# A change to a kernel

A Trainium2 kernel in raw Bass. Each change is traced through the code before it is run; then its result is given, and at the end why.

## The inputs

From the reference program:

~~~python
D_MODEL = 2048
BATCH = 1
SEQ = 256
DEPTH = 2
D_MIX = D_MODEL
HEAD_DIM = 128
N_HEADS_A = 8
N_HEADS_B = 8
D_A = N_HEADS_A * HEAD_DIM
D_B = N_HEADS_B * HEAD_DIM
IDX_HEADS = 16
IDX_DIM = 64
TOPK_MAX = 256
Q_BLOCK = 128
RET_CHUNK = 128
N_BUCKETS = 32
MAX_EXACT = 16
MAX_DISTANCE = 128
ROPE_BASE = 10000.0
EPS = 1e-6
IN_SIZES = (D_A, HEAD_DIM, HEAD_DIM, D_A, IDX_HEADS * IDX_DIM, IDX_DIM, IDX_HEADS, D_B, D_B, D_B, D_B)
N_IN = 2 * D_A + 2 * HEAD_DIM + IDX_HEADS * IDX_DIM + IDX_DIM + IDX_HEADS + 4 * D_B
DEPTH_2 = 1
PLE_DIM = 256
D_CONV = D_MODEL // 2
CONV_K = 3
D_REC = D_MODEL // 2
HG_HEAD_DIM = 128
HG_HEADS = D_REC // HG_HEAD_DIM
HG_VDIM = D_REC // HG_HEADS
CHUNK = 64
LB_FLOOR = 1e-30
IN_SPLITS = [D_CONV, D_CONV, D_CONV, D_CONV,
             D_REC, D_REC, D_REC, D_REC,
             D_MODEL, D_MODEL]
IN_COLS = sum(IN_SPLITS)
_drawn_inputs = setup_inputs
def setup_inputs(seed=0):
    out = dict(first_inputs(seed))
    for name, value in second_inputs(seed + 1).items():
        if name != "x":
            out[name + "_2"] = value
    return out
def setup_inputs(seed=0):
    import zlib
    import numpy as np
    out = dict(_drawn_inputs(seed))
    spreads = {}
    factors = {'q_norm_gain': 8.0,
     'k_norm_gain': 8.0,
     'ret_norm_gain': 4.968,
     'norm_mix_g_2': 4.236,
     'hg_norm_g_2': 64.0,
     'ple_norm_g_2': 64.0,
     'final_norm_g_2': 7.743,
     'p_2': 8.0,
     'w_ple_gate_2': 8.0,
     'w_ple_proj_2': 8.0}
    for name, (base, spread) in spreads.items():
        noise = np.random.default_rng([zlib.crc32(name.encode()), seed]).standard_normal(out[name].shape)
        drawn = base * np.exp(spread * noise) if base else spread * noise
        out[name] = __import__('jax').numpy.asarray(drawn.astype(out[name].dtype))
    for name, factor in factors.items():
        out[name] = (out[name] * factor).astype(out[name].dtype)
    return out
~~~

## The kernel

This version passes the check below. Parts that the changes do not touch are left out, as marked.

~~~python
from contextlib import ExitStack, contextmanager
import math
import numpy as np
import concourse.bass as bass
from concourse import mybir
F32 = mybir.dt.float32
F32R = mybir.dt.float32r
I32 = mybir.dt.int32
U8 = mybir.dt.uint8
ALU = mybir.AluOpType
ACT = mybir.ActivationFunctionType
AX = mybir.AxisListType.X
ds = bass.ds
P = 128
D = 2048
S = 256
M = S // P
KT = D // P
DEPTH = 2
HD = 128
NH = 8
# ... lines 22 to 26 left out
EPS = 1e-6
SCALE = HD ** -0.5
CH = 512
# ... lines 30 to 45 left out
C_MASK = C_ID + P
C_INV = C_MASK + 2 * P
C_QG = C_INV + HD // 2
C_KG = C_QG + M * NH
# ... lines 50 to 56 stand in the diff
               ("lb_param_2", 8), ("ret_norm_gain", 16), ("q_norm_gain", 2), ("k_norm_gain", 2)):
    V2[_n] = (_at, _k)
    _at += _k
NV2 = _at
LEVELS = 7
RAW = 4
SPL = 4
def constants():
# ... lines 65 to 72 left out
    for m in range(M):
        t = (m * P + r)[:, None]
        k[:, C_QG + m * NH:C_QG + (m + 1) * NH] = np.exp(lg[None, :] * t)
        k[:, C_KG + m * NH:C_KG + (m + 1) * NH] = np.exp(-lg[None, :] * t) * SCALE
# ... lines 77 to 88 stand in the diff
        self.eng, self.sem, self.n, self.i, self.per, self.base = eng, sem, start, None, 0, 0
    def wait(self, more=1):
        self.n += more
        self.eng.wait_ge(self.sem, self.n + self.base if self.i is None else self.i * self.per + (self.base + self.n))
    def skip(self, n):
        self.n += n
    def rest(self, n):
        self.eng.wait_ge(self.sem, self.n + n)
@contextmanager
def loop(eng, turns, per):
    with eng.Fori(0, turns) as i:
        for s, n in per.items():
            s.i, s.per, s.base, s.n = i, n, s.n, 0
        yield i
        for s, n in per.items():
            assert s.n == n, (s.sem, s.n, n)
            s.i, s.n, s.base = None, s.base + turns * n, 0
def bc(ap, n):
    return ap.unsqueeze(len(ap.shape)).broadcast_to([*ap.shape, n])
def build(nc, x, c, positions, rel_bias, norm_gain, w_mod, b_mod, w_in, q_norm_gain, k_norm_gain, ret_norm_gain,
# ... lines 109 to 111 left out
    with ctx:
        def sb(name, shape, dt=F32):
            return ctx.enter_context(nc.sbuf_tensor(name, shape, dt))
        def sem(name):
            return ctx.enter_context(nc.semaphore(name))
        xres = sb("xres", [P, M, D])
        ht_hi = sb("ht_hi", [P, KT, S], F32R)
        ht_lo = sb("ht_lo", [P, KT, S], F32R)
        proj = sb("proj", [P, M, 8192])
        raw = sb("raw", [P, RAW, 4, CH])
        w_hi = sb("w_hi", [P, SPL, 2, CH], F32R)
# ... lines 123 to 129 stand in the diff
        lbc = sb("lbc", [P, 3 * NH])
        cs = proj[:, 1, N_IN + 384:N_IN + 640].rearrange("p (a m d) -> p a m d", a=2, m=M)
        xn = sb("xn", [P, 2, M, P])
        ktile = proj[:, 0, N_IN:N_IN + S]
        mb = proj[:, 1, N_IN:N_IN + 384]
        st = sb("st", [P, 64])
# ... lines 136 to 140 left out
        eps = kst[:, C_EPS:C_EPS + 1]
        ones = kst[:, C_MASK + P:C_MASK + P + 1]
        ones128 = kst[:, C_MASK + P:C_MASK + 2 * P]
# ... lines 144 to 160 left out
        bias = scr[:, 0:3072].rearrange("p (h k) -> p h k", h=NH)
# ... lines 162 to 174 left out
        wk = scr[:, 0:2048].rearrange("p (n t) -> p n t", t=S)
        wq = scr[:, 2048:4096].rearrange("p (n t) -> p n t", t=S)
        hq = scr[:, 4096:4352]
        hk = scr[:, 4352:4608]
        hs = scr[:, 4608:5120]
        hb = scr[:, 5120:5376]
        hat = scr[:, 5376:5632].rearrange("p (m t) -> p m t", m=M)
        hax = scr[:, 5632:5760]
        hy = scr[:, 5888:6144].rearrange("p (m d) -> p m d", m=M)
# ... lines 184 to 189 stand in the diff
        gates = nc.dram_tensor("gates", (DEPTH * KT, P), F32, kind="Internal").ap()
        s_const = sem("s_const")
        s_x = sem("s_x")
        s_vec = sem("s_vec")
# ... lines 194 to 204 left out
        dve_passed = sem("dve_passed")
        act_link = sem("act_link")
# ... lines 207 to 265 left out
        lbc_ready = sem("lbc_ready")
        hg_in = sem("hg_in")
        hg_turned = sem("hg_turned")
# ... lines 269 to 285 stand in the diff
        cv_u = sem("cv_u")
        cv_c = sem("cv_c")
        cv_y = sem("cv_y")
# ... lines 289 to 306 left out
        def two(j, col, n):
            return (wa2 if j < 2 else wb2)[:, 4 * (j % 2):4 * (j % 2) + 4, ds(col, n)]
        REC, GATES, CONV = 4096, 8192, 0
# ... lines 310 to 312 left out
        def _(sp):
            free = Seen(sp, raw_read)
            sp.dma_start(vcol[0:96, 0:P], b_mod.rearrange("l (k p) -> (l k) p", p=P)).then_inc(s_vec, 16)
            sp.dma_start(vcol[96:128, 0:P], norm_gain.rearrange("l (k p) -> (l k) p", p=P)).then_inc(s_vec, 16)
            for name, ap in (("c", c), ("norm_mix_g_2", norm_mix_g_2), ("hg_norm_g_2", hg_norm_g_2),
                             ("ple_norm_g_2", ple_norm_g_2), ("lb_param_2", lb_param_2),
                             ("ret_norm_gain", ret_norm_gain), ("q_norm_gain", q_norm_gain),
                             ("k_norm_gain", k_norm_gain)):
                o, k = V2[name]
                sp.dma_start(xn[o:o + k, 0, 0, :], ap.rearrange("l (k p) -> (l k) p", p=P)).then_inc(s_vec, 16)
# ... lines 323 to 329 stand in the diff
                    sp.dma_start(raw[:, j, 0:kts, 0:width], src(j, col, width)).then_inc(raw_landed[j], 16)
            for l in range(DEPTH):
                with loop(sp, 12, {free: 8}) as i:
                    pieces(full(wm[l]), i * CH, CH)
                if l == 0:
                    sp.dma_start(xres[:, :, :], x_rows).then_inc(s_x, 16)
            sp.wait_ge(gate_rows, 1)
            sp.dma_start(gates.rearrange("(l k) p -> k l p", l=DEPTH),
                         ttmp[0:KT, 0:DEPTH * P].rearrange("k (l p) -> k l p", l=DEPTH)).then_inc(gate_out, 16)
            sp.wait_ge(gate_out, 16)
# ... lines 340 to 354 left out
            for j in range(RAW):
                free.wait(2)
                sp.dma_start(raw[:, j, 0:2, :], wp2[:, :, j * CH:(j + 1) * CH]).then_inc(raw_landed[j], 16)
            sp.wait_ge(fin_ready, 2)
            sp.dma_start(out_rows, proj[:, :, 0:D]).then_inc(s_out, 16)
            sp.wait_ge(s_out, 16)
        @block.tensor
        def _(pe):
            pe.sem_inc(split_used, SPL)
            pe.sem_inc(turned, 2)
            pe.sem_inc(mod_summed, 2)
            pe.sem_inc(qi_turned, 2)
            pe.sem_inc(qn_turned, 2)
            pe.sem_inc(rqk_turned, 2)
            pe.sem_inc(hg_turned, 1)
            pe.sem_inc(cv_turned, 2)
# ... lines 371 to 378 stand in the diff
                            taken.wait()
# ... lines 380 to 398 stand in the diff
                with loop(pe, n, {t_in: 2, t_lo: 2}):
                    for b in range(2):
                        t_in.wait()
# ... lines 402 to 406 left out
            pe.wait_ge(s_const, 32)
            pe.transpose(tps[:, 0, 0:P], vcol[:, 0:P], ident)
            pe.transpose(tps[:, 0, P:P + NV2], xn[0:NV2, 0, 0, :], ident[0:NV2, 0:NV2]).then_inc(vec_turned, 1)
            m_sum, m_taken = Seen(pe, raw_read, 8), Seen(pe, mod_taken)
            for l in range(DEPTH):
                with loop(pe, 6, {m_sum: 16, m_taken: 2}):
                    for b in range(2):
                        m_sum.wait(8)
                        m_taken.wait()
                        for j in range(4):
                            for e in range(4):
                                mm = pe.matmul(tps[:, b, j:j + 1], macc[:, b, e, j * P:(j + 1) * P], ones,
                                               start=e == 0, stop=e == 3)
                        mm.then_inc(mod_summed, 1)
# ... lines 421 to 500 left out
            for l in range(DEPTH):
# ... lines 502 to 507 left out
                sparse_heads()
                retention()
                rt.rest(2)
# ... lines 511 to 548 stand in the diff
                    for b in range(2):
                        cin.wait()
                        cy.wait()
                        for m in range(M):
                            pe.transpose(tps[:, b, m * P:(m + 1) * P], xn[:, b, m, :], ident)
                            tr = pe.transpose(tps[:, b, S + m * P:S + (m + 1) * P], lgc[:, b, m, :], ident)
                        tr.then_inc(cv_turned, 1)
            lgc = scr[:, 3584:4096].rearrange("p (b m d) -> p b m d", b=2, m=M)
# ... lines 557 to 565 stand in the diff
            t_lo.rest(2)
            pe.wait_ge(cv_lo, 2 + 8)
            gemm(4, chunk_halves(1), 4)
# ... lines 569 to 578 left out
        def _(act):
            act.sem_inc(acc_taken, 2)
            act.sem_inc(mod_taken, 2)
            act.sem_inc(ret_taken, 2)
# ... lines 583 to 588 left out
            slot_free = Seen(act, split_used)
            results = Seen(act, split_used, SPL)
            t_out = Seen(act, turned, 2)
            def link(ins):
# ... lines 593 to 599 stand in the diff
                    evac(g, b)
                def body(t, first):
                    for x in range(nh):
                        j = x // halves % RAW
                        if x % halves == 0:
                            landed[j].wait(16)
                        slot_free.wait()
                        act.activation(w_hi[:, x % SPL, :, 0:width],
                                       raw[:, j, 2 * (x % halves):2 * (x % halves) + 2, 0:width],
                                       ACT.Copy).then_inc(hi_ready, 1)
# ... lines 610 to 618 stand in the diff
                if evac:
                    take(turns * gb - 1, (turns * gb - 1) % 2)
                else:
                    results.skip(turns * nh)
# ... lines 623 to 635 left out
            def row_sums(n_x):
                for m in range(M):
                    act.activation(proj[:, m, 0:D], xres[:, m, :], ACT.Square, accum_out=st[:, m:m + 1])\
                       .then_inc(act_link, 1)
                linked.wait(2)
                act.activation(st[:, 2:4], st[:, 0:2], ACT.Sqrt, bias=eps, scale=1.0 / D).then_inc(root_ready, 1)
# ... lines 642 to 646 left out
            act.activation(cs[:, 0, :, :], ang_n, ACT.Sin, bias=kst[:, C_HPI:C_HPI + 1]).then_inc(rot_done, 1)
            act.wait_ge(lb_stats, 1)
            act.activation(lb_t[:, 1, :], lb_t[:, 0, :], ACT.Exp).then_inc(lb_exp, 1)
# ... lines 650 to 662 left out
            def to_proj(width=CH, col0=0, func=ACT.Copy, base=0):
                def evac(g, b):
# ... lines 665 to 667 left out
            for l in range(DEPTH):
# ... lines 669 to 687 left out
                with loop(act, 4, {qtn: 2, dr: 4}):
                    qtn.wait(2)
                    act.activation(qt, tps[:, 0, :].rearrange("p (b t) -> p b t", b=2), ACT.Copy).then_inc(qit_ready, 1)
                    for b in range(2):
                        for e in range(2):
                            dr.wait()
                            act.activation(sps[:, e, 0:384], sps[:, e, 0:384], ACT.Relu).then_inc(relu_ready, 1)
                with loop(act, 4, {qnt: 2, mx: 2, pbt: 2}):
# ... lines 696 to 699 left out
                    for b in range(2):
                        mx.wait()
                        act.activation(lg[:, b, 0:P], lg[:, b, 0:P], ACT.Exp, bias=st[:, 44 + 2 * b:45 + 2 * b],
                                       accum_out=st[:, 48 + 2 * b:49 + 2 * b])
                        act.activation(lg[:, b, P:384], lg[:, b, P:384], ACT.Exp, bias=st[:, 45 + 2 * b:46 + 2 * b],
                                       accum_out=st[:, 49 + 2 * b:50 + 2 * b]).then_inc(probs_ready, 1)
                    for b in range(2):
                        pbt.wait()
                        act.activation(pt[:, b, :], tps[:, b, 0:384], ACT.Copy).then_inc(pt_ready, 1)
                with loop(act, 4, {rqt_t: 2, rout: 2, rvar: 1}) as i:
# ... lines 710 to 713 left out
                    for b in range(2):
                        rout.wait()
                        for m in range(M):
                            r = act.activation(ro[:, b, m, :], sps[:, b, m * P:(m + 1) * P], ACT.Copy,
                                               scale=kst[:, ds(C_QG + m * NH + 2 * i + b, 1)])
                        r.then_inc(ret_taken, 1)
                    rvar.wait()
                    act.activation(st[:, 0:4], mv[:, :, 1], ACT.Sqrt, bias=eps).then_inc(ret_root, 1)
                turn(NH // 2)
                turn(NH // 2, kt0=NH, scale=v2("ret_norm_gain", l * NH, NH))
                act.dma_start(proj[:, 0, 0:D], gates[l * KT:(l + 1) * KT, :].rearrange("k p -> (k p)")
                              .partition_broadcast(P)).then_inc(gate_bc, 16)
                split(2, 16, 8)
# ... lines 727 to 734 stand in the diff
                    def evac(g, b):
# ... lines 736 to 765 stand in the diff
            act.wait_ge(cv_hi, 1)
            with loop(act, 4, {cvt: 2, cvc: 2}) as i:
                for b in range(2):
                    cvt.wait()
                    act.activation(ut[:, b, 2:258], tps[:, b, 0:S], ACT.Copy).then_inc(cv_u, 1)
                for b in range(2):
                    cvc.wait()
                    act.activation(ht_hi[:, ds(2 * i + b, 1), :].rearrange("p a t -> p (a t)"), ct[:, b, :],
                                   ACT.Copy).then_inc(cv_hi, 1)
# ... lines 775 to 787 left out
            for m in range(M):
                act.activation(proj[:, m, 0:D], xres[:, m, :], ACT.Square, accum_out=st[:, m:m + 1]).then_inc(act_link, 1)
            linked.wait(2)
            act.activation(st[:, 2:4], st[:, 0:2], ACT.Sqrt, bias=eps, scale=1.0 / D).then_inc(root_ready, 1)
        @block.vector
        def _(dve):
            dve.sem_inc(raw_read, 8)
            dve.sem_inc(turn_lo, 2)
            dve.sem_inc(dots_used, 2)
            dve.sem_inc(y_ready, 2)
            dve.sem_inc(logits_ready, 2)
            dve.sem_inc(yb_ready, 2)
            dve.sem_inc(hg_y, 1)
            dve.sem_inc(cv_y, 2)
            dve.sem_inc(cv_lo, 2)
            linked = Seen(dve, dve_link)
            def link(ins):
                ins.then_inc(dve_link, 1)
                linked.wait()
# ... lines 807 to 813 stand in the diff
                    evac(g, b)
                def body(t, first):
                    for x in range(nh):
                        j = x // halves % RAW
                        hi.wait()
                        inc = 2 // halves
                        dve.tensor_tensor(w_lo[:, x % SPL, :, 0:width],
                                          raw[:, j, 2 * (x % halves):2 * (x % halves) + 2, 0:width],
                                          w_hi[:, x % SPL, :, 0:width].bitcast(F32), ALU.subtract).then_inc(raw_read, 1)
# ... lines 823 to 831 stand in the diff
                        body(i + 1, False)
                if evac:
                    take(turns * gb - 1, (turns * gb - 1) % 2)
                else:
                    results.skip(turns * nh)
            owners = {}
            def turn(n, kt0=0, scale=None, bias=None):
                per = {t_hi: 2}
# ... lines 840 to 843 left out
                with loop(dve, n, per) as i:
                    for b in range(2):
# ... lines 846 to 854 left out
                        elif scale is not None:
                            r = dve.scalar_tensor_tensor(o, tps[:, b, 0:S], scale[:, ds(2 * i + b, 1)], h,
                                                         ALU.mult, ALU.subtract)
                        else:
                            r = dve.tensor_tensor(o, tps[:, b, 0:S], h, ALU.subtract)
# ... lines 860 to 866 stand in the diff
                r = dve.tensor_scalar(ang[:, m, :], kst[:, C_INV:C_INV + HD // 2], pcol[:, m:m + 1], None, ALU.mult)
            link(r)
            big = 1.5 * 2 ** 23
            link(dve.tensor_scalar(ang_n, ang, 1.0 / (2 * math.pi), big, ALU.mult, ALU.add))
# ... lines 871 to 888 left out
            with loop(dve, NB, {}) as i:
                dve.tensor_tensor(onehot[:, ds(i, 1), :].rearrange("p a k -> p (a k)"), bucket,
                                  kst[:, ds(C_B + i, 1)].broadcast_to([P, 384]), ALU.is_equal).then_inc(onehot_ready, 1)
            dve.wait_ge(vec_ready, 1)
            lp = v2("lb_param_2", 0, NH)
            dve.tensor_tensor(lb_t[:, 0, :], lp, lp, ALU.subtract).then_inc(lb_stats, 1)
# ... lines 895 to 904 left out
            for l in range(DEPTH):
                per = {m_free: 2, m_prev: 16}
                per.update({s: 32 for s in m_land})
                with loop(dve, 6, per):
                    for b in range(2):
                        m_free.wait()
                        for j in range(RAW):
                            m_land[j].wait(16)
                            for u in range(2):
                                m_prev.wait()
                                for e in (2 * u, 2 * u + 1):
                                    kt = 4 * j + e
# ... lines 917 to 936 left out
            for l in range(DEPTH):
# ... lines 938 to 995 left out
                with loop(dve, 4, {rsr: 2, rtk: 2, rrt: 1, linked: 3}) as i:
# ... lines 997 to 1007 left out
                    dve.sem_inc(dve_passed, 1)
# ... lines 1009 to 1024 left out
                def gated(g, b):
                    xfree.wait()
                    dve.tensor_tensor(proj[:, 1, b * 1024:(b + 1) * 1024].rearrange("p (m n) -> p m n", m=M),
                                      acc[:, b, :, :],
                                      proj[:, 0, ds(g * CH, CH)].unsqueeze(1).broadcast_to([P, M, CH]),
                                      ALU.mult).then_inc(acc_taken, 1)
                owners[gated] = {xfree: 2}
                split(2, 16, 8, evac=gated)
# ... lines 1033 to 1089 stand in the diff
            with loop(dve, 4, {cuu: 2, chh: 2, cll: 2, linked: 6}) as i:
                for b in range(2):
                    cll.wait()
                    cuu.wait()
# ... lines 1094 to 1099 left out
                    dve.tensor_tensor(ct[:, b, :], ct[:, b, :], tps[:, b, S:2 * S], ALU.mult).then_inc(cv_y, 1)
                for b in range(2):
                    chh.wait()
                    at = ds(2 * i + b, 1)
                    dve.tensor_tensor(ht_lo[:, at, :].rearrange("p a t -> p (a t)"), ct[:, b, :],
                                      ht_hi[:, at, :].rearrange("p a t -> p (a t)").bitcast(F32),
                                      ALU.subtract).then_inc(cv_lo, 1)
# ... lines 1107 to 1112 left out
            def add_x(g, b):
                xs = xres[:, :, ds(g * CH, CH)]
                dve.tensor_tensor(xs, acc[:, b, :, :], xs, ALU.add).then_inc(acc_taken, 1)
# ... lines 1116 to 1124 left out
            dve.tensor_tensor(xres[:, :, :], xres[:, :, :], proj[:, :, 0:D], ALU.add).then_inc(x_ready, 1)
# ... lines 1126 to 1132 left out
        def _(pool):
            pool.sem_inc(x_ready, 2)
            linked = Seen(pool, pool_link)
            def link(ins):
                ins.then_inc(pool_link, 1)
                linked.wait()
# ... lines 1139 to 1170 left out
            for l in range(DEPTH):
# ... lines 1172 to 1193 left out
                with loop(pool, 4, {qnf: 2, lbf: 2}) as i:
                    for b in range(2):
                        h = 2 * i + b
                        qnf.wait()
                        pool.tensor_tensor(xn[:, b, :, :], proj[:, :, ds(QA + h * HD, HD)],
                                           rs9[:, :, ds(h, 1)].broadcast_to([P, M, HD]), ALU.mult).then_inc(qn_ready, 1)
                        lbf.wait()
                        pool.tensor_tensor(lb_s[:, b, :], bias[:, ds(h, 1), :].rearrange("p a k -> p (a k)"), mb,
                                           ALU.add).then_inc(lb_ready, 1)
# ... lines 1203 to 1207 left out
                with loop(pool, 4, {rqf: 2, linked: 2, rdone: 2}) as i:
                    for b in range(2):
# ... lines 1210 to 1217 left out
                        pool.tensor_tensor(rqk[:, b, :, :, half:HD], t4[2], t4[3], ALU.add).then_inc(rot_done, 1)
# ... lines 1219 to 1222 left out
                for g in range(4):
                    accs.wait()
                    b = g % 2
                    t = xres[:, :, g * CH:(g + 1) * CH]
                    pool.tensor_tensor(t, t, proj[:, 1, b * 1024:(b + 1) * 1024].rearrange("p (m n) -> p m n", m=M),
# ... lines 1228 to 1243 stand in the diff
            lgc = scr[:, 3584:4096].rearrange("p (b m d) -> p b m d", b=2, m=M)
            with loop(pool, 4, {cvf: 2}) as i:
                for b in range(2):
                    k = 2 * i + b
# ... lines 1248 to 1263 left out
def kernel(**inputs):
# ... lines 1265 to 1268 left out
    consts, levels = constants()
# ... lines 1270 to 1276 left out
~~~

## The check

Each version is built for the chip and then run in the instruction-level simulator with its race detector on. The run must end, and the outputs must be finite and agree with the reference within bounds. A version can fail by a data race, a semaphore race, a deadlock, NaN or inf, wrong values, a read of memory that it has not written, or a refusal by the build. The simulator fills memory that was never written with NaN and refuses most reads of bytes that still belong to an earlier tile. The race detector takes semaphore waits and drains, with what follows from them, as order. Queue order serves between TensorE's matmuls and transposes, except in the row-tile case below; on another engine it does not order a compute instruction's write after an earlier compute instruction's read, whatever the distance. It also counts as data races, when nothing orders them, two engines on one PSUM bank and 32-partition quadrant, reads included; two matmuls from different row tiles of one tiling mode into one bank and quadrant; and two Pool instructions in which different Q7 cores both read or both write the same 16 partitions, the cores being counted from each operand's start partition. A wait on an engine's compute instruction covers its earlier compute instructions. Most reads of SBUF or PSUM bytes last written under another tensor's name are refused, padding included.

## Change 1, to the kernel above

~~~diff
--- before.py
+++ after.py
@@ -50,7 +50,8 @@
 C_B = C_KG + M * NH
 C_EPS = C_B + NB
 C_HPI = C_EPS + 1
-C_N = C_HPI + 1
+C_PW = C_HPI + 1
+C_N = C_PW + 2
 V1 = {"b_mod": (0, 96), "norm_gain": (96, 32)}
 V2, _at = {}, 0
 for _n, _k in (("c", 16), ("norm_mix_g_2", 16), ("hg_norm_g_2", 8), ("ple_norm_g_2", 16), ("conv_w_2", 24),
@@ -77,12 +78,13 @@
     k[:, C_B:C_B + NB] = np.arange(NB)
     k[:, C_EPS] = EPS
     k[:, C_HPI] = math.pi / 2
-    lv = np.zeros((P, LEVELS + 1, P), np.float32)
+    k[:, C_PW:C_PW + 2] = -0.5
+    lv = np.zeros((P, 5, P), np.float32)
     for n in range(LEVELS):
         b = 64 >> n
-        lv[:, n] = ((r[:, None] // (2 * b) == r[None, :] // (2 * b)) & (r[:, None] // b % 2 == 0)
-                    & (r[None, :] // b % 2 == 1))
-    lv[:, LEVELS] = np.eye(P)
+        lv[:, max(n - 3, 0)] += ((r[:, None] // (2 * b) == r[None, :] // (2 * b)) & (r[:, None] // b % 2 == 0)
+                                 & (r[None, :] // b % 2 == 1))
+    lv[:, 4] = np.eye(P)
     return k, lv
 class Seen:
     def __init__(self, eng, sem, start=0):
@@ -123,7 +125,7 @@
         w_lo = sb("w_lo", [P, SPL, 2, CH], F32R)
         scr = sb("scr", [P, 6144])
         kst = sb("kst", [P, C_N])
-        lvm = sb("lvm", [P, LEVELS + 1, P], U8)
+        lvm = sb("lvm", [P, 5, P], U8)
         vcol = sb("vcol", [P, P + NV2])
         modc = sb("modc", [P, DEPTH * 48])
         acol = sb("acol", [P, DEPTH * KT])
@@ -184,6 +186,12 @@
         cg2 = scr[:, 0:2048].rearrange("p (m n) -> p m n", m=M)
         ut = scr[:, 2048:2048 + 2 * 258].rearrange("p (b t) -> p b t", b=2)
         ct = scr[:, 2560 + 8:2560 + 8 + 512].rearrange("p (b t) -> p b t", b=2)
+        def level_views(dst, src):
+            for n in range(LEVELS):
+                h = 64 >> n
+                dv, sv = (a.rearrange("p (n two t) -> p n two t", two=2, t=h) for a in (dst[:, n, :], src))
+                yield (n, (dv[:, :, 0, :], sv[:, :, 0, :]), (dv[:, :, 1, :], sv[:, :, 1, :]),
+                       sv[:, :, 0, h - 1:h].broadcast_to([P, S // (2 * h), h]))
         acc = ctx.enter_context(nc.psum_tensor("acc", [P, 2, M, CH], F32))
         tps = ctx.enter_context(nc.psum_tensor("tps", [P, 2, CH], F32))
         sps = ctx.enter_context(nc.psum_tensor("sps", [P, 2, CH], F32))
@@ -269,17 +277,18 @@
         hg_sig = sem("hg_sig")
         hg_f = sem("hg_f")
         hg_ln = sem("hg_ln")
-        hg_d = sem("hg_d")
         hg_w = sem("hg_w")
-        hg_wq = sem("hg_wq")
-        hg_wk = sem("hg_wk")
+        hg_b = sem("hg_b")
+        hg_d1 = sem("hg_d1")
+        hg_d2 = sem("hg_d2")
+        hg_x1 = sem("hg_x1")
+        hg_x2 = sem("hg_x2")
+        hg_rstd = sem("hg_rstd")
         hg_a = sem("hg_a")
         hg_at = sem("hg_at")
-        hg_ax = sem("hg_ax")
         hg_axr = sem("hg_axr")
         hg_o = sem("hg_o")
         hg_ss = sem("hg_ss")
-        hg_root = sem("hg_root")
         hg_y = sem("hg_y")
         cv_in = sem("cv_in")
         cv_turned = sem("cv_turned")
@@ -323,7 +332,7 @@
             o, k = V2["conv_w_2"]
             sp.dma_start(xn[o:o + k, 0, 0, :], conv_w_2[0].rearrange("t (k p) -> (t k) p", p=P)).then_inc(s_vec, 16)
             sp.dma_start(kst[:, :], consts).then_inc(s_const, 16)
-            sp.dma_start(scr[:, 3072:4096], levels.rearrange("p n t -> p (n t)")).then_inc(s_const, 16)
+            sp.dma_start(scr[:, 3072:3712], levels.rearrange("p n t -> p (n t)")).then_inc(s_const, 16)
             def pieces(src, col, n, width=CH, kts=4):
                 for j in range(RAW):
                     free.wait(2)
@@ -371,8 +380,8 @@
             lo = Seen(pe, raw_read, 8 + 8 * 12 * DEPTH)
             taken = Seen(pe, acc_taken)
             t_in, t_lo = Seen(pe, turn_in), Seen(pe, turn_lo)
-            def gemm(turns, halves, group, width=CH):
-                def body():
+            def gemm(turns, halves, group, width=CH, side=None, side_per=None):
+                def body(t, first):
                     for x, (slot, kts) in enumerate(halves):
                         buf = x // group % 2
                         if x % group == 0:
@@ -380,19 +389,26 @@
                         lo.wait()
                         for u, kt in enumerate(kts):
                             for m in range(M):
-                                hi_m, lo_m = (t[:, kt, m * P:(m + 1) * P] for t in (ht_hi, ht_lo))
-                                first, last = x % group == 0 and u == 0, x % group == group - 1 and u == len(kts) - 1
+                                hi_m, lo_m = (a[:, kt, m * P:(m + 1) * P] for a in (ht_hi, ht_lo))
+                                start, stop = x % group == 0 and u == 0, x % group == group - 1 and u == len(kts) - 1
                                 o = acc[:, buf, m, 0:width]
-                                pe.matmul(o, hi_m, w_hi[:, slot, u, 0:width], start=first, stop=False)
+                                pe.matmul(o, hi_m, w_hi[:, slot, u, 0:width], start=start, stop=False)
                                 pe.matmul(o, hi_m, w_lo[:, slot, u, 0:width], start=False, stop=False)
-                                mm = pe.matmul(o, lo_m, w_hi[:, slot, u, 0:width], start=False, stop=last)
+                                mm = pe.matmul(o, lo_m, w_hi[:, slot, u, 0:width], start=False, stop=stop)
                         mm.then_inc(split_used, 1)
+                        if side:
+                            side(t, x, first)
                 taken.rest(2)
-                if turns == 1:
-                    body()
+                per = {taken: len(halves) // group, lo: len(halves)}
+                if side:
+                    body(0, True)
+                    with loop(pe, turns - 1, {**per, **side_per}) as i:
+                        body(i + 1, False)
+                elif turns == 1:
+                    body(0, True)
                 else:
-                    with loop(pe, turns, {taken: len(halves) // group, lo: len(halves)}):
-                        body()
+                    with loop(pe, turns, per) as i:
+                        body(i, False)
             def chunk_halves(n):
                 return [(h % SPL, (2 * h, 2 * h + 1)) for h in range(8)] * n
             def turn(n):
@@ -511,38 +527,44 @@
                 turn(KT // 2)
                 t_lo.rest(2)
                 gemm(2, chunk_halves(2), 8)
-            hin, hsig, hwq, hwk, hat_r, haxr, hyr = (Seen(pe, s) for s in (
-                hg_in, hg_sig, hg_wq, hg_wk, hg_at, hg_axr, hg_y))
-            def hgrn():
-                with loop(pe, NH, {hin: 1, hsig: 1, hwq: 1, hwk: 1, hat_r: 2, haxr: 1, hyr: 1}) as i:
+            hin, hx1, hx2, hat_r, haxr, hyr = (Seen(pe, s) for s in (hg_in, hg_x1, hg_x2, hg_at, hg_axr, hg_y))
+            def hgrn_out(g):
+                haxr.wait()
+                hat_r.wait()
+                v = [proj[:, m, ds(2048 + g * HD, HD)] for m in range(M)]
+                pe.matmul(tps[:, 1, S:S + P], hat[:, 0, :], v[0], start=True, stop=True)
+                pe.matmul(tps[:, 1, S + P:2 * S], hat[:, 1, :], v[1], start=True, stop=False)
+                pe.matmul(tps[:, 1, S + P:2 * S], hax, v[0], start=False, stop=True).then_inc(hg_o, 1)
+            def hgrn(t, x, first):
+                g, n = 2 * t + x // 8, x % 8
+                begin = first and x < 8
+                if n == 0:
                     hin.wait()
                     for b in range(2):
                         for m in range(M):
                             tr = pe.transpose(tps[:, 0, b * S + m * P:b * S + (m + 1) * P], xn[:, b, m, :], ident)
                     tr.then_inc(hg_turned, 1)
-                    hsig.wait()
-                    hwq.wait()
-                    hwk.wait()
-                    for r in range(2):
-                        if r == 1:
-                            hat_r.wait()
-                        for n in range(4 * r, 4 * r + 4):
-                            for m in range(M):
-                                rows = slice(m * P, (m + 1) * P)
-                                kk = wk[:, n, rows] if n < LEVELS else hk[:, rows]
-                                qq = wq[:, n, rows] if n < LEVELS else hq[:, rows]
-                                mm = pe.matmul(sps[:, n % 4 // 2, (n % 2 * 2 + m) * P:(n % 2 * 2 + m + 1) * P], kk, qq,
-                                               start=True, stop=True)
-                        mm.then_inc(hg_a, 1)
-                    pe.matmul(tps[:, 0, 0:P], wk[:, LEVELS, 0:P], wq[:, LEVELS, P:S], start=True,
-                              stop=True).then_inc(hg_ax, 1)
-                    haxr.wait()
-                    hat_r.wait()
+                if n == 3 and not begin:
+                    hgrn_out(g - 1)
+                if n == 7:
+                    hx1.wait()
+                    hx2.wait()
                     hyr.wait()
-                    v = [proj[:, m, ds(2048 + i * HD, HD)] for m in range(M)]
-                    pe.matmul(tps[:, 1, 0:P], hat[:, 0, :], v[0], start=True, stop=True)
-                    pe.matmul(tps[:, 1, P:S], hat[:, 1, :], v[1], start=True, stop=False)
-                    pe.matmul(tps[:, 1, P:S], hax, v[0], start=False, stop=True).then_inc(hg_o, 1)
+                    for m in range(M):
+                        c0 = m * P
+                        def score(lv, s0, t0, h, o):
+                            return pe.matmul(o, wk[:, lv, c0 + s0:c0 + s0 + h], wk[:, lv, c0 + t0:c0 + t0 + h],
+                                             start=True, stop=True)
+                        region = [sps[:, r // 2, (r % 2 * 2 + m) * P:(r % 2 * 2 + m + 1) * P] for r in range(4)]
+                        for r in range(4):
+                            score(3 + r, 0, 0, P, region[r])
+                        for lv in range(3):
+                            h = 64 >> lv
+                            for s0 in range(0, P, 2 * h):
+                                score(lv, s0, s0 + h, h, region[0][s0:s0 + h, s0 + h:s0 + 2 * h])
+                        pe.matmul(tps[:, 1, c0:c0 + P], hk[:, c0:c0 + P], hq[:, c0:c0 + P], start=True, stop=True)
+                    pe.matmul(tps[:, 0, 0:P], wk[:, LEVELS, 0:P], wk[:, LEVELS, P:S], start=True,
+                              stop=True).then_inc(hg_a, 1)
             cin, cy = Seen(pe, cv_in), Seen(pe, cv_y)
             def conv():
                 with loop(pe, 4, {cin: 2, cy: 2}):
@@ -557,9 +579,12 @@
             turn(KT // 2)
             t_lo.rest(2)
             for col, n in W2_PARTS:
-                gemm(n // 2, chunk_halves(2), 8)
                 if col == GATES:
-                    hgrn()
+                    gemm(n // 2, chunk_halves(2), 8, side=hgrn,
+                         side_per={s: 2 for s in (hin, hx1, hx2, hat_r, haxr, hyr)})
+                    hgrn_out(NH - 1)
+                else:
+                    gemm(n // 2, chunk_halves(2), 8)
             conv()
             cy.rest(2)
             turn(NH // 2)
@@ -593,7 +618,7 @@
                 ins.then_inc(act_link, 1)
                 linked.wait()
             linked = Seen(act, act_link)
-            def split(turns, nh, group, width=CH, halves=2, evac=None):
+            def split(turns, nh, group, width=CH, halves=2, evac=None, side=None, side_per=None):
                 gb = nh // group
                 def take(g, b):
                     results.wait(group)
@@ -610,9 +635,11 @@
                         if evac and x % group == min(3, group - 1) and not (first and x < group):
                             g = x // group - 1
                             take(t * gb + g, g % 2)
+                        if side:
+                            side(t, x, first)
                 body(0, True)
                 if turns > 1:
-                    per = {slot_free: nh, results: nh if evac else 0}
+                    per = {slot_free: nh, results: nh if evac else 0, **(side_per or {})}
                     per.update({s: 16 * nh // (RAW * halves) for s in landed})
                     with loop(act, turns - 1, per) as i:
                         body(i + 1, False)
@@ -727,8 +754,35 @@
             xr.wait(4)
             row_sums(2)
             turn(KT // 2, scale=v2("norm_mix_g_2", 0, KT))
-            hgt, hgf, hgd, hga, hgo = (Seen(act, s) for s in (hg_turned, hg_f, hg_d, hg_ax, hg_o))
+            hgt, hgf, hgd1, hgd2, hga, hgo = (Seen(act, s) for s in (hg_turned, hg_f, hg_d1, hg_d2, hg_a, hg_o))
             hgt.skip(1)
+            def hgrn_cross():
+                hga.wait()
+                act.activation(hax, tps[:, 0, 0:P], ACT.Copy).then_inc(hg_axr, 1)
+            def hgrn_squares():
+                hgo.wait()
+                for m in range(M):
+                    act.activation(hy[:, m, :], tps[:, 1, S + m * P:S + (m + 1) * P], ACT.Square,
+                                   accum_out=st[:, m:m + 1]).then_inc(hg_ss, 1)
+            def hgrn(t, x, first):
+                n = x % 8
+                begin = first and x < 8
+                if n == 0 and not begin:
+                    hgrn_cross()
+                if n == 2:
+                    hgt.wait()
+                    act.activation(hs[:, 0:S], tps[:, 0, S:2 * S], ACT.Sigmoid)
+                    act.activation(hk, tps[:, 0, S:2 * S], ACT.Sigmoid, scale=-1.0)
+                    act.activation(hq, tps[:, 0, 0:S], ACT.Copy).then_inc(hg_sig, 1)
+                if n == 3:
+                    hgf.wait()
+                    act.activation(hs, hs, ACT.Ln).then_inc(hg_ln, 1)
+                if n == 5:
+                    hgd1.wait()
+                    hgd2.wait()
+                    act.activation(wk, wk, ACT.Exp).then_inc(hg_w, 1)
+                if n == 6 and not begin:
+                    hgrn_squares()
             ngroups = 2 + DEPTH * (NCH + 1 + 4)
             for col, n in W2_PARTS:
                 if col == CONV:
@@ -736,30 +790,17 @@
                         act.activation(cg2[:, :, ds(g * CH, CH)], acc[:, b, :, :], ACT.Copy).then_inc(acc_taken, 1)
                 else:
                     evac = to_proj(func=ACT.Sigmoid if col == GATES else ACT.Copy, base=4096 if col == GATES else 0)
-                split(n // 2, 16, 8, evac=evac)
+                if col == GATES:
+                    split(n // 2, 16, 8, evac=evac, side=hgrn, side_per={s: 2 for s in (hgt, hgf, hgd1, hgd2, hga, hgo)})
+                    hgrn_cross()
+                    hgrn_squares()
+                else:
+                    split(n // 2, 16, 8, evac=evac)
                 ngroups += n
                 if col == REC:
                     act.wait_ge(acc_taken, ngroups)
                     act.activation(proj[:, :, 0:1024], proj[:, :, 0:1024], ACT.Silu).then_inc(ga_ready, 1)
                     act.activation(proj[:, :, 3072:4096], proj[:, :, 3072:4096], ACT.Silu).then_inc(ga_ready, 1)
-                if col == GATES:
-                    with loop(act, NH, {hgt: 1, hgf: 1, hgd: 1, hga: 1, hgo: 1, linked: 2}):
-                        hgt.wait()
-                        act.activation(hs[:, 0:S], tps[:, 0, S:2 * S], ACT.Sigmoid)
-                        act.activation(hk, tps[:, 0, S:2 * S], ACT.Sigmoid, scale=-1.0)
-                        act.activation(hq, tps[:, 0, 0:S], ACT.Copy).then_inc(hg_sig, 1)
-                        hgf.wait()
-                        act.activation(hs, hs, ACT.Ln).then_inc(hg_ln, 1)
-                        hgd.wait()
-                        act.activation(wk, wk, ACT.Exp).then_inc(hg_w, 1)
-                        hga.wait()
-                        act.activation(hax, tps[:, 0, 0:P], ACT.Copy).then_inc(hg_axr, 1)
-                        hgo.wait()
-                        for m in range(M):
-                            act.activation(hy[:, m, :], tps[:, 1, m * P:(m + 1) * P], ACT.Square,
-                                           accum_out=st[:, m:m + 1]).then_inc(act_link, 1)
-                        linked.wait(2)
-                        act.activation(st[:, 2:4], st[:, 0:2], ACT.Sqrt, bias=eps, scale=1.0 / HD).then_inc(hg_root, 1)
             act.wait_ge(acc_taken, ngroups)
             act.activation(proj[:, :, 2048:3072], proj[:, :, 2048:3072], ACT.Silu).then_inc(ga_ready, 1)
             cvt, cvc = Seen(act, cv_turned, 2), Seen(act, cv_y, 2)
@@ -807,7 +848,7 @@
             hi = Seen(dve, hi_ready)
             results = Seen(dve, split_used, SPL)
             t_hi, t_lo = Seen(dve, turn_hi), Seen(dve, turn_lo)
-            def split(turns, nh, group, width=CH, halves=2, evac=None):
+            def split(turns, nh, group, width=CH, halves=2, evac=None, side=None, side_per=None):
                 gb = nh // group
                 def take(g, b):
                     results.wait(group)
@@ -823,9 +864,11 @@
                         if evac and x % group == min(3, group - 1) and not (first and x < group):
                             g = x // group - 1
                             take(t * gb + g, g % 2)
+                        if side:
+                            side(t, x, first)
                 body(0, True)
                 if turns > 1:
-                    per = {hi: nh, results: nh if evac else 0}
+                    per = {hi: nh, results: nh if evac else 0, **(side_per or {})}
                     if evac in owners:
                         per.update(owners[evac])
                     with loop(dve, turns - 1, per) as i:
@@ -860,7 +903,7 @@
                         r.then_inc(turn_lo, 1)
             dve.wait_ge(s_pos, 48)
             dve.wait_ge(s_const, 32)
-            dve.tensor_copy(lvm[:, :, :], scr[:, 3072:4096].rearrange("p (n t) -> p n t", t=P))
+            dve.tensor_copy(lvm[:, :, :], scr[:, 3072:3712].rearrange("p (n t) -> p n t", t=P))
             dve.tensor_copy(prow, prow_i)
             link(dve.tensor_copy(pcol, pcol_i))
             for m in range(M):
@@ -1033,57 +1076,67 @@
                 accs.skip(4)
             row_scale()
             turn(KT // 2, scale=v2("norm_mix_g_2", 0, KT))
-            hatd = Seen(dve, hg_at)
-            hsg, hln, hwr, har, hrt = (Seen(dve, s) for s in (hg_sig, hg_ln, hg_w, hg_a, hg_root))
+            hsg, hln, hwr, har, hrt = (Seen(dve, s) for s in (hg_sig, hg_ln, hg_w, hg_a, hg_rstd))
+            bsc = hb.rearrange("p (m t) -> p m t", m=M)
+            lfs = hs[:, 0:S].rearrange("p (m t) -> p m t", m=M)
+            def hgrn_merge():
+                har.wait()
+                for r in range(5):
+                    dve.sem_inc(dve_passed, 1)
+                    src = (sps[:, r // 2, r % 2 * S:(r % 2 + 1) * S] if r < 4 else tps[:, 1, 0:S])\
+                        .rearrange("p (m t) -> p m t", m=M)
+                    o = dve.copy_predicated(hat, lvm[:, r, :].unsqueeze(1).broadcast_to([P, M, P]), src)
+                    if r < 4:
+                        link(o)
+                o.then_inc(hg_at, 1)
+            def hgrn_y(g):
+                hrt.wait()
+                for m in range(M):
+                    og = proj[:, m, ds(3072 + g * HD, HD)]
+                    r = dve.scalar_tensor_tensor(og, tps[:, 1, S + m * P:S + (m + 1) * P], st[:, 4 + m:5 + m], og,
+                                                 ALU.mult, ALU.mult)
+                r.then_inc(hg_y, 1)
+            def hgrn(t, x, first):
+                g, n = 2 * t + x // 8, x % 8
+                begin = first and x < 8
+                if n == 1 and not begin:
+                    hgrn_merge()
+                if n == 2:
+                    hsg.wait()
+                    one_lb, floor = lbc[:, ds(g, 1)], lbc[:, ds(NH + g, 1)]
+                    dve.tensor_scalar(hk, hk, one_lb, None, ALU.mult)
+                    link(dve.tensor_scalar(hb, hs[:, 0:S], one_lb, floor, ALU.mult, ALU.add))
+                    dve.tensor_scalar(hs[:, 0:S], hb, 2.0 ** -60, None, ALU.max)
+                    dve.tensor_scalar(hs[:, S:2 * S], hb, 2.0 ** -60, 2.0 ** 60, ALU.min, ALU.mult).then_inc(hg_f, 1)
+                if n == 4:
+                    hln.wait()
+                    link(dve.tensor_tensor(hs[:, 0:S], hs[:, 0:S], hs[:, S:2 * S], ALU.add))
+                    for m in range(M):
+                        r = dve.tensor_tensor_scan(bsc[:, m, :], ones128, lfs[:, m, :], 0.0, ALU.mult, ALU.add)
+                    r.then_inc(hg_b, 1)
+                    hbd.wait()
+                    for _, first_half, second, mid in level_views(wk, hb):
+                        dve.tensor_tensor(second[0], second[1], mid, ALU.subtract)
+                    dve.tensor_copy(wk[:, LEVELS, P:S], hb[:, P:S]).then_inc(hg_d2, 1)
+                if n == 6:
+                    hwr.wait()
+                    for _, first_half, second, mid in level_views(wk, hq):
+                        dve.tensor_tensor(second[0], second[0], second[1], ALU.mult)
+                    dve.tensor_tensor(wk[:, LEVELS, P:S], wk[:, LEVELS, P:S], hq[:, P:S], ALU.mult).then_inc(hg_x2, 1)
+                if n == 7 and not begin:
+                    hgrn_y(g - 1)
+            hbd = Seen(dve, hg_b)
             for col, n in W2_PARTS:
-                split(n // 2, 16, 8)
                 accs.skip(n)
                 if col == GATES:
                     gar.wait(2)
                     link(dve.memset(hat, 0.0))
-                    bsc = hb.rearrange("p (m t) -> p m t", m=M)
-                    lfs = hs[:, 0:S].rearrange("p (m t) -> p m t", m=M)
-                    with loop(dve, NH, {hsg: 1, hln: 1, hwr: 1, har: 2, hrt: 1, hatd: 2, linked: 10}) as i:
-                        hsg.wait()
-                        one_lb, floor = lbc[:, ds(i, 1)], lbc[:, ds(NH + i, 1)]
-                        dve.tensor_scalar(hk, hk, one_lb, None, ALU.mult)
-                        link(dve.tensor_scalar(hb, hs[:, 0:S], one_lb, floor, ALU.mult, ALU.add))
-                        dve.tensor_scalar(hs[:, 0:S], hb, 2.0 ** -60, None, ALU.max)
-                        dve.tensor_scalar(hs[:, S:2 * S], hb, 2.0 ** -60, 2.0 ** 60, ALU.min, ALU.mult).then_inc(hg_f, 1)
-                        hln.wait()
-                        link(dve.tensor_tensor(hs[:, 0:S], hs[:, 0:S], hs[:, S:2 * S], ALU.add))
-                        for m in range(M):
-                            r = dve.tensor_tensor_scan(bsc[:, m, :], ones128, lfs[:, m, :], 0.0, ALU.mult, ALU.add)
-                        link(r)
-                        for n in range(LEVELS):
-                            h = 64 >> n
-                            bv = hb.rearrange("p (n two t) -> p n two t", two=2, t=h)
-                            dv = wk[:, n, :].rearrange("p (n two t) -> p n two t", two=2, t=h)
-                            mid = bv[:, :, 0, h - 1:h].broadcast_to([P, S // (2 * h), h])
-                            dve.tensor_tensor(dv[:, :, 0, :], mid, bv[:, :, 0, :], ALU.subtract)
-                            dve.tensor_tensor(dv[:, :, 1, :], bv[:, :, 1, :], mid, ALU.subtract)
-                        dve.tensor_tensor(wk[:, LEVELS, 0:P], hb[:, P - 1:P].broadcast_to([P, P]), hb[:, 0:P], ALU.subtract)
-                        dve.tensor_copy(wk[:, LEVELS, P:S], hb[:, P:S]).then_inc(hg_d, 1)
-                        hwr.wait()
-                        dve.tensor_tensor(wq, wk, hq.unsqueeze(1).broadcast_to([P, LEVELS + 1, S]), ALU.mult)\
-                           .then_inc(hg_wq, 1)
-                        for r2 in range(2):
-                            har.wait()
-                            for n in range(4 * r2, 4 * r2 + 4):
-                                src = sps[:, n % 4 // 2, (n % 2) * S:(n % 2 + 1) * S].rearrange("p (m t) -> p m t", m=M)
-                                dve.sem_inc(dve_passed, 1)
-                                r = dve.copy_predicated(hat, lvm[:, n, :].unsqueeze(1).broadcast_to([P, M, P]), src)
-                                if n % 4 < 3:
-                                    link(r)
-                            r.then_inc(hg_at, 1)
-                            hatd.wait()
-                        hrt.wait()
-                        link(dve.reciprocal(st[:, 4:6], st[:, 2:4]))
-                        for m in range(M):
-                            g = proj[:, m, ds(3072 + i * HD, HD)]
-                            r = dve.scalar_tensor_tensor(g, tps[:, 1, m * P:(m + 1) * P], st[:, 4 + m:5 + m], g,
-                                                         ALU.mult, ALU.mult)
-                        r.then_inc(hg_y, 1)
+                    split(n // 2, 16, 8, side=hgrn,
+                          side_per={hsg: 2, hln: 2, hwr: 2, har: 2, hrt: 2, hbd: 2, linked: 12})
+                    hgrn_merge()
+                    hgrn_y(NH - 1)
+                else:
+                    split(n // 2, 16, 8)
             dve.memset(ut, 0.0).then_inc(cv_hi, 1)
             cuu, chh, cll = Seen(dve, cv_u), Seen(dve, cv_hi, 1), Seen(dve, cv_lo)
             cw = v2("conv_w_2", 0, 24)
@@ -1228,16 +1281,32 @@
                                        ALU.add).then_inc(x_ready, 1)
             rstd.wait()
             turn(KT // 2, x_tile)
-            hin = Seen(pool, hg_turned)
-            hwq = Seen(pool, hg_wq)
+            hin, hbr, hwr, hss = (Seen(pool, s) for s in (hg_turned, hg_b, hg_w, hg_ss))
             accs.skip(16)
             pool.wait_ge(ga_ready, 2 * DEPTH + 2)
-            with loop(pool, NH, {hin: 1, hwq: 1}) as i:
+            def hgrn_scale():
+                hss.wait(2)
+                link(pool.tensor_scalar(st[:, 2:4], st[:, 0:2], 1.0 / HD, EPS, ALU.mult, ALU.add))
+                pool.tensor_tensor(st[:, 4:6], st[:, 2:4], kst[:, C_PW:C_PW + 2], ALU.pow).then_inc(hg_rstd, 1)
+            def hgrn(g, first):
                 hin.wait()
-                pool.tensor_copy(xn[:, 0, :, :], proj[:, :, ds(i * HD, HD)])
-                pool.tensor_copy(xn[:, 1, :, :], proj[:, :, ds(1024 + i * HD, HD)]).then_inc(hg_in, 1)
-                hwq.wait()
-                pool.tensor_tensor(wk, wk, hk.unsqueeze(1).broadcast_to([P, LEVELS + 1, S]), ALU.mult).then_inc(hg_wk, 1)
+                pool.tensor_copy(xn[:, 0, :, :], proj[:, :, ds(g * HD, HD)])
+                pool.tensor_copy(xn[:, 1, :, :], proj[:, :, ds(1024 + g * HD, HD)]).then_inc(hg_in, 1)
+                hbr.wait()
+                for _, first_half, second, mid in level_views(wk, hb):
+                    pool.tensor_tensor(first_half[0], mid, first_half[1], ALU.subtract)
+                pool.tensor_tensor(wk[:, LEVELS, 0:P], hb[:, P - 1:P].broadcast_to([P, P]), hb[:, 0:P],
+                                   ALU.subtract).then_inc(hg_d1, 1)
+                hwr.wait()
+                for _, first_half, second, mid in level_views(wk, hk):
+                    pool.tensor_tensor(first_half[0], first_half[0], first_half[1], ALU.mult)
+                pool.tensor_tensor(wk[:, LEVELS, 0:P], wk[:, LEVELS, 0:P], hk[:, 0:P], ALU.mult).then_inc(hg_x1, 1)
+                if not first:
+                    hgrn_scale()
+            hgrn(0, True)
+            with loop(pool, NH - 1, {hin: 1, hbr: 1, hwr: 1, hss: 2, linked: 1}) as i:
+                hgrn(i + 1, False)
+            hgrn_scale()
             accs.skip(8)
             pool.wait_ge(ga_ready, 2 * DEPTH + 3)
             cvf = Seen(pool, cv_turned)
~~~

### Trace

1. The hunks, in order.
   - Constants: C_PW adds two columns of -0.5, and the masks become 5 planes.
   - Buffers: lvm shrinks to 5 planes, `level_views` is added over wk, and wq goes out of use.
   - Semaphores: hg_b, hg_d1, hg_d2, hg_x1, hg_x2 and hg_rstd replace hg_d, hg_wq, hg_wk, hg_ax and hg_root.
   - SP: stages 640 mask columns.
   - PE: `gemm` gains `side`. `hgrn` is spread over 8 halves per head, with scores in sps and tps[:,1,0:S], the cross product in tps[:,0,0:P], and the output in tps[:,1,S:2S].
   - ACT: `split` gains `side`, with cross copy at n=0, sigmoid at 2, Ln at 3, Exp at 5 and squares at 6.
   - DVE: merge at n=1, gates at 2, scan at 4, products at 6, y at 7.
   - Pool: does the first halves and computes rstd by pow.

2. Masks. Levels 0..3 go into plane 0 through `max(n - 3, 0)`, levels 4, 5 and 6 into planes 1, 2 and 3, and the identity into 4. In PE, region r first takes level 3+r in full. Region 0 is then overwritten at [0:64, 64:128] (level 0), at [0:32, 32:64] and [64:96, 96:128] (level 1), and in four 16-row blocks at partitions 0, 32, 64 and 96 (level 2). All start partitions are multiples of 32. The contraction always spans 128 rows, so there is one row tile. Level 3 blocks lie inside 16-wide squares and are not overwritten. The values agree with the masks.

3. Is all of wk written before `act.activation(wk, wk, ACT.Exp)`? For each n<7 Pool writes the first halves and DVE the second. Plane 7 gets 0:P from Pool and P:S from DVE. ACT waits on hg_d1 and hg_d2. Each exponent is mid minus an earlier prefix, or a later prefix minus mid, so it is at most zero. Closed.

4. Counts per two heads. DVE links: four in the merge, one at n=2 and one at n=4, six per head, and `linked: 12` matches. Pool has one link and two hss per head, as its loop states. PE has one of each of its six semaphores per head, and the skewed hgrn_out still gives two per turn. The last output, merge and y follow the loops on each engine.

5. Can the interleaving deadlock? For head 1, ACT n=0 copies half 8, then waits hg_a(0), which PE posts after half 7. DVE has produced w_lo for half 8 before its merge at n=1. PE then reaches the transposes, releasing ACT n=2. DVE n=2 releases Ln, DVE n=4 and Pool release Exp, and PE n=7 gets x1, x2 and y. Pool computes rstd(0) after x1(1), with squares(0) fed by PE n=3. No cycle appears.

6. PSUM tps[:,1] and sps. Scores(g) wait on hg_y(g-1), which follows rstd and the squares. `hgrn_out(g)` waits on hg_at(g), after the identity plane has been read. The squares read S:2S after hg_o, and the next scores come only after y. These accesses are ordered.

7. PSUM tps[:,0]. Head 0's cross product is written at PE half 7 by `pe.matmul(tps[:, 0, 0:P], ...)` with hg_a to 1. ACT reads it in `act.activation(hax, tps[:, 0, 0:P], ACT.Copy).then_inc(hg_axr, 1)`, called at n=0 of head 1. PE at half 8 writes all 512 columns of the same bank by the transposes of head 1. Does anything place the ACT read before those transposes? The waits PE meets between hg_a and the transposes are taken, lo and hin.

8. Taking those waits in turn.
   - taken: acc_taken starts 2 ahead, so group 1 needs at most results taken two groups back, and ACT takes happen at half 3. That predates cross(0).
   - lo for half 8: raw_read comes from DVE after hi_ready for half 8. ACT increments hi_ready in the split copy, and `side(t, x, first)`, holding the cross copy, comes after it in the same turn. ACT may make this copy once PE has used half 4, since SPL is 4.
   - hin: hg_in to 2 comes from Pool's hgrn(1), which needs `hin.wait()` at hg_turned 2 (initial 1 plus head 0's transposes). It follows Pool's own x1(0), with hg_w(0) before it. None of these follows cross(0).

9. A middle head: hg_in(g+1) follows Pool's scale(g-1), hence ACT squares(g-1) at n=6 of head g. ACT's cross(g) is later, at n=0 of head g+1. The gap recurs.

10. PE's `haxr.wait()` stands in hgrn_out, called at n=3, three halves after the transposes. The removed PE block had haxr.wait within the same head, before the next head's transposes, so that order was lost. The 12 matmuls of half 8 give time but no order. The PSUM page of the Trainium skill says TensorE writing a bank and quadrant while ScalarE reads it raises a collision, and that such a pair needs a semaphore by bank and quadrant. Here the very columns 0:P also overlap.

11. The remaining places. Pool's `ALU.pow` acts on two SBUF operands of two fp32 columns; the Trainium skill does not say whether pow is accepted there. st[:,4:6] is rewritten by Pool for head g only after hg_ss(g), behind PE's wait on hg_y(g-1). hk and hq are rewritten by ACT after the next transposes, behind PE's waits on x1 and x2. The hat memset now precedes the GATES split but follows `gar.wait(2)` after the REC part. W2_PARTS is among the left-out lines.

12. The finding is an unordered pair on tps bank 0: ACT's read of cross(g) against PE's transposes of head g+1, missing its wait on every schedule from head 1 on. The race detector should report it. A refusal over pow is a lesser possibility. The forecast is a data race.

Verdict before the run: it fails with a data race (chance of passing: 7 in 100).

### Result

The version failed with a data race.

~~~text
PsumBankConflict: PSUM bank conflict (core 0): Activation READ(tps) and the earlier PE WRITE(tps) both use PSUM bank 4, partitions 0-31, and nothing orders them: the earlier instruction is PE instruction #5513 and engine Activation is only synchronized with PE instructions through #5497.
Prior Instruction I-2864 :  PE Matmult out=[dt.float32@tps_set+384:[[1024, 128], [1, 128]]] in=[dt.float32@kst_set:[[516, 128], [1, 128]], dt.float32@xn_set+384:[[512, 128], [1, 128]]] start_tensor_calc=True stop_tensor_calc=True is_transpose=True tile_size=(128, 128) tile_position=(0, 0)  update:S[hg_turned]++1
Current Instruction I-6011 : ACT Activation wait:S[hg_a]>=1 out=[dt.float32@scr_set+5632:[[6144, 128], [1, 128]]] in=[dt.float32@tps_set:[[1024, 128], [1, 128]], 0, 1, 0] func=ActivationFunctionType.Copy  update:S[hg_axr]++1
~~~

## Trying a fix

Steps 7 to 10 found it. PE #5497 is the cross product that raises hg_a; 12 matmuls and 4 transposes later, #5513 writes bank 4, unordered with ACT's hg_a>=1 read. PE must take hg_axr before the transposes; the last head keeps its wait before hgrn_out.

~~~diff
--- before.py
+++ after.py
@@ -530,5 +530,4 @@
             hin, hx1, hx2, hat_r, haxr, hyr = (Seen(pe, s) for s in (hg_in, hg_x1, hg_x2, hg_at, hg_axr, hg_y))
             def hgrn_out(g):
-                haxr.wait()
                 hat_r.wait()
                 v = [proj[:, m, ds(2048 + g * HD, HD)] for m in range(M)]
@@ -540,4 +539,6 @@
                 begin = first and x < 8
                 if n == 0:
+                    if not begin:
+                        haxr.wait()
                     hin.wait()
                     for b in range(2):
@@ -583,4 +584,5 @@
                     gemm(n // 2, chunk_halves(2), 8, side=hgrn,
                          side_per={s: 2 for s in (hin, hx1, hx2, hat_r, haxr, hyr)})
+                    haxr.wait()
                     hgrn_out(NH - 1)
                 else:
~~~

Each head's transposes now follow the previous cross copy, and hax is still awaited before its matmul. PE still waits twice per turn, once in the first body and once at the end. ACT posts hg_axr after its half 8 copy, which needs only earlier halves, so no cycle forms. Pool's pow and the numerics, not reached before, remain the main risk. Chance of passing: 82 in 100.

The patched version passed the check.

The run confirms that `haxr.wait()` before `hin.wait()` cures the fault and that the counts balance; the patched version was not run on a chip. PE gives up overlapping its transposes with the cross copy. "PE must take hg_axr" is too strong: Pool could await it before hg_in. "needs only earlier halves" leaves out the load that half 8 awaits in `landed[j].wait(16)`. In `pieces` such a load waits only for reads of earlier halves (`free.wait(2)`), so it adds no cycle.

## Why change 1 failed

The deciding rule comes from the check and the Trainium skill's PSUM page: accesses of two engines to one bank and quadrant need an order between them, given by waits or drains or by what follows from them. Before the change, the same head's `haxr.wait()` gave that order ahead of the next transposes. A chip is exposed too, since a late ACT read can collide (`PSUM_COLLISION`) or fetch transposed data instead of the cross product. How often that happens is not run.

The trace in hindsight. Steps 7 to 10 decided it and hold. Step 3 is wrong that each exponent has mid in it: `dve.tensor_copy(wk[:, LEVELS, P:S], hb[:, P:S])` keeps the bare prefix. The doubt in step 11 about `ALU.pow` on Pool is settled for the build and the simulator: the patched version keeps the pow and passed the check, values included. The order of W2_PARTS in step 11 rests on left-out lines.

To carry over. When a per-head block is spread over pipeline steps, take each PSUM bank and 32-partition quadrant that two engines touch, reads included, and check that waits or drains, or what follows from them, order each engine's access after the other engine's access before it. A wait that survives but now stands after the overwrite gives no protection.
